# A change to a kernel

A Trainium2 kernel in Tile. Each change is traced through the code before it is run; then its result is given, and at the end why.

## The inputs

From the reference program:

~~~python
D_MODEL = 1024
BATCH = 1
SEQ = 256
DEPTH = 2
N_MIXERS = 2
N_HEADS = 16
HEAD_DIM = D_MODEL // N_HEADS
MOBA_BLOCK = 256
MOBA_TOPK = 3
Q_CHUNK = 32
ROPE_THETA = 10000.0
CONV_WIDTH = 3
D_FF = 2816
RMS_EPS = 1e-6
NEG_INF = -1e30
N_CONV_LAYERS = (DEPTH + 1) // 2
N_ATTN_LAYERS = DEPTH // 2
POOL_WINDOWS = (2, 4, 8, 16)
POOL_GROUP = D_MODEL // 8
POOL_WIDTH = POOL_GROUP * len(POOL_WINDOWS)
SSM_D_INNER = D_MODEL
SSM_HEAD_DIM = 64
SSM_HEADS = SSM_D_INNER // SSM_HEAD_DIM
SSM_GROUPS = 2
SSM_STATE = 128
SSM_CONV = 4
SSM_CHUNK = 128
SSM_CONV_DIM = SSM_D_INNER + 2 * SSM_GROUPS * SSM_STATE
EVEN_IN = POOL_WIDTH + SSM_D_INNER + SSM_CONV_DIM + SSM_HEADS
EVEN_MIX = POOL_WIDTH + SSM_D_INNER
FOX_HEADS = 8
FOX_HEAD_DIM = 64
FOX_WIDTH = FOX_HEADS * FOX_HEAD_DIM
MLA_HEADS = 8
MLA_NOPE = 64
MLA_ROPE = 32
MLA_V = 64
MLA_Q_RANK = 512
MLA_KV_RANK = 256
ODD_IN = 3 * FOX_WIDTH + FOX_HEADS + MLA_Q_RANK + MLA_KV_RANK + MLA_ROPE
ATTN_BLOCK = 128
LN_EPS = 1e-5
def setup_inputs(seed=0):
    out = dict(first_inputs(seed))
    for name, value in second_inputs(seed + 1).items():
        if name != "x":
            out[name + "_2"] = value
    return out
def setup_inputs(seed=0):
    import zlib
    import numpy as np
    out = dict(_drawn_inputs(seed))
    spreads = {}
    factors = {'ffn_norm': 3.149,
     'pool_scale_2': 3.271,
     'conv_b_2': 8.0,
     'q_norm_w_2': 8.0,
     'kv_norm_w_2': 8.0,
     'fgate_b_2': 36.136}
    for name, (base, spread) in spreads.items():
        noise = np.random.default_rng([zlib.crc32(name.encode()), seed]).standard_normal(out[name].shape)
        drawn = base * np.exp(spread * noise) if base else spread * noise
        out[name] = __import__('jax').numpy.asarray(drawn.astype(out[name].dtype))
    for name, factor in factors.items():
        out[name] = (out[name] * factor).astype(out[name].dtype)
    return out
~~~

## The kernel

This version passes the check below. Parts that the changes do not touch are left out, as marked.

~~~python
import math
from contextlib import ExitStack
import numpy as np
import concourse.bass as bass
import concourse.tile as tile
from concourse import mybir
from concourse._compat import with_exitstack
F32 = mybir.dt.float32
F32R = mybir.dt.float32r
AF = mybir.ActivationFunctionType
ALU = mybir.AluOpType
AX = mybir.AxisListType
PSUM = bass.MemoryType.PSUM
P = 128
T = 256
D = 1024
KD = 8
FF = 2816
MF = 22
RMS_EPS = 1e-6
LN_EPS = 1e-5
ALPHA = 4.0 ** 0.25
NEG = -1e30
CHUNK = 2048
PIECE = 1024
NB = 9
LOOK = 8
def _plan():
    pieces = []
    def col(name, ks, c0, w=P):
        pieces.append([(name, k, ((c0, c0 + w),)) for k in ks])
    def ffn_conv(l):
        for m in range(MF):
            col(f"up{l}", range(KD), m * P)
            col(f"up{l}", range(KD), FF + m * P)
    def ffn_glu(l):
        for m in range(MF):
            col(f"gate{l}", range(KD), m * P)
            col(f"lift{l}", range(KD), m * P)
    def down(name):
        for m in range(KD):
            for ks in (range(0, 8), range(8, 16), range(16, 22)):
                col(name, ks, m * P)
    def tok(name, c0, w, kt):
        for k in range(0, kt, 2):
            for half in range(w // 512):
                pieces.append([(name, k + i, ((c0 + half * 512, c0 + half * 512 + 512),)) for i in range(2)])
    for j in range(KD):
        for base in (D, 2 * D, 0):
            col("sc_in", range(KD), base + j * P)
    for m in range(KD):
        col("sc_out", range(KD), m * P)
    ffn_conv(0)
    down("down0")
    tok("qkv", 2 * D, 512, KD)
    for j in range(KD):
        col("qkv", range(KD), j * P)
        col("qkv", range(KD), D + j * P)
        if 2 <= j < 6:
            pieces.append([("qkv", 2 * j - 4 + i, ((2 * D + 512, 3 * D),)) for i in range(2)])
    for m in range(KD):
        col("wo", range(KD), m * P)
    ffn_conv(1)
    down("down1")
    for name in EVEN_ORDER:
        if name[0] == "u":
            pieces.append([("even_in", 2 * int(name[1]) + i, ((0, 512),)) for i in range(2)])
        else:
            col("even_in", range(KD), EVEN_COL[name], 16 if name == "dt" else P)
    pieces.append([("pool", g, ((0, P),)) for g in range(4)])
    for m in range(0, KD, 2):
        pieces.append([("even_out", k, ((i * P, i * P + P),)) for i in (m, m + 1) for k in range(4)])
    for m in range(KD):
        col("even_out", range(4, 12), m * P)
    ffn_glu(0)
    down("down2")
    for c0 in ODD_TILES[:6]:
        col("odd_in", range(KD), c0)
    tok("odd_in", 1024, 512, KD)
    pieces.append([("odd_in", k, ((2312, 2344),) * 3 + ((1536, 1544),)) for k in range(KD)])
    for m in range(0, 4, 2):
        pieces.append([("uq", k, tuple((h * 96, h * 96 + 64) for h in (2 * i, 2 * i + 1)))
                       for i in (m, m + 1) for k in range(4)])
    pieces.append([("uq", k, tuple((h * 96 + 64, h * 96 + 96) for h in range(4 * i, 4 * i + 4)))
                   for i in range(2) for k in range(4)])
    pieces.append([("ukv", k, tuple((h * P, h * P + 64) for h in (2 * i, 2 * i + 1)))
                   for i in range(4) for k in range(2)])
    pieces.append([("ukv", k, tuple((h * P + 64, h * P + P) for h in range(8))) for k in range(2)])
    for c0 in ODD_TILES[6:]:
        col("odd_in", range(KD), c0)
    for m in range(KD):
        col("odd_out", ODD_ORDER, m * P)
    ffn_glu(1)
    down("down3")
    return pieces
EVEN_COL = {}
for _j in range(8):
    EVEN_COL[f"z{_j}"] = 512 + _j * P
for _j in range(12):
    EVEN_COL[f"c{_j}"] = 1536 + _j * P
EVEN_COL["dt"] = 3072
EVEN_ORDER = "z0 z1 z2 c8 c9 c10 dt c11 c0 z3 c1 u0 c2 z4 u1 c3 z5 u2 c4 z6 u3 c5 z7 c6 c7".split()
SEG_AT = (14, 14, 15, 15, 20, 20, 21, 21)
MUL_AT = (16, 17, 18, 19, 22, 24, 26, 27)
SILU_AT = {}
ODD_CQ = [1544 + j * P for j in range(4)]
ODD_CKV = [2056 + j * P for j in range(2)]
ODD_TILES = ODD_CQ + ODD_CKV
ODD_ORDER = (4, 5, 6, 7, 0, 1, 2, 3)
for _j in range(4):
    ODD_TILES = ODD_TILES + [_j * P, 512 + _j * P]
def _width(unit):
    return sum(b - a for a, b in unit[2])
PLAN = _plan()
WIDTHS = [sum(_width(u) for u in piece) for piece in PLAN]
def _chunks():
    out, cur, tot = [], [], 0
    for i, w in enumerate(WIDTHS):
        cap = PIECE if len(out) < 4 else CHUNK
        if cur and tot + w > cap:
            out.append((cur, tot))
            cur, tot = [], 0
        cur.append(i)
        tot += w
    out.append((cur, tot))
    return out
CHUNKS = _chunks()
PARS = [("mix0", 8), ("sc_w0", 8), ("sc_w1", 8), ("sc_w2", 8), ("ffn0", 8), ("mix1", 8), ("ffn1", 8), ("final", 8)]
# ... lines 129 to 138 left out
NPAR = _o
WIN = 2 * P + 16
CSTS = [("ident", P), ("tri", P), ("ones", P), ("cos", T), ("sin", T), ("cos2", T), ("sin2", T), ("rot", P),
# ... lines 142 to 146 left out
NCST = _o
KEEP = COFF["mask"]
LATE = COFF["win"]
@with_exitstack
def _core(ctx: ExitStack, tc: tile.TileContext, ws, xT, par_d, cst_d, out_d, stop=99):
    nc = tc.nc
    PE, ACT, DVE = nc.tensor, nc.scalar, nc.vector
    const = ctx.enter_context(tc.tile_pool(name="const", bufs=1))
    wpool = ctx.enter_context(tc.tile_pool(name="wpool", bufs=1))
    acts = ctx.enter_context(tc.tile_pool(name="acts", bufs=1))
    tmp = ctx.enter_context(tc.tile_pool(name="tmp", bufs=2))
    pp = ctx.enter_context(tc.tile_pool(name="pp", bufs=1, space=PSUM))
    class Stream:
        def __init__(self):
            self.off = self.nload = self.nprep = self.nget = 0
            self.raw, self.made, self.where, self.half = {}, [], {}, []
            for ci, (ids, tot) in enumerate(CHUNKS):
                o = 0
                for i in ids:
                    self.where[i] = (ci, o)
                    o += WIDTHS[i]
        def load(self):
            if self.nload >= len(CHUNKS):
                return
            ids, tot = CHUNKS[self.nload]
            t = wpool.tile([P, CHUNK], F32, name="raw", bufs=3)
            nc.sync.dma_start(t[:, :tot], ws[self.off:self.off + P * tot].rearrange("(p c) -> p c", p=P))
            self.off += P * tot
            self.raw[self.nload] = t
            self.nload += 1
        def prep(self):
            i = self.nprep
            ci, o = self.where[i]
            w = WIDTHS[i]
            raw = self.raw[ci][:, o:o + w]
            hi = wpool.tile([P, PIECE], F32R, name="whi", bufs=NB)
            lo = wpool.tile([P, PIECE], F32R, name="wlo", bufs=NB)
            ACT.activation(hi[:, :w], raw, AF.Copy)
            self.made.append((hi, lo))
            self.half.append((i, ci, raw, hi[:, :w], lo[:, :w]))
            self.nprep += 1
        def low(self):
            for i, ci, raw, hi, lo in self.half:
                DVE.tensor_tensor(lo, raw, hi.bitcast(F32), op=ALU.subtract)
                if i == CHUNKS[ci][0][-1]:
                    del self.raw[ci]
                    self.load()
            self.half = []
        def high(self, most=1, ahead=LOOK):
            while most > 0 and self.nprep < min(self.nget + ahead, len(PLAN)):
                self.prep()
                most -= 1
        def fill(self, most=1, ahead=LOOK):
            self.high(most, ahead)
            self.low()
        def get(self, *names):
            i = self.nget
            assert PLAN[i][0][0] in names, (i, PLAN[i][0], names)
            self.fill(1, 1)
            hi, lo = self.made[i]
            self.made[i] = None
            self.nget += 1
            units, o = [], 0
            for u in PLAN[i]:
                w = _width(u)
                units.append((hi[:, o:o + w], lo[:, o:o + w]))
                o += w
            return units
    W = Stream()
    par = const.tile([P, NPAR], F32, name="par")
    cst = const.tile([P, KEEP], F32, name="cst")
    def pc(name, j=0, n=1):
        return par[:, POFF[name] + j:POFF[name] + j + n]
    def cc(name, a=0, b=None):
        w = dict(CSTS)[name]
        return cst[:, COFF[name] + a:COFF[name] + (w if b is None else b)]
    x = [acts.tile([P, T], F32, name=f"x{k}") for k in range(KD)]
    nc.sync.dma_start(par[:, 0:64], par_d[:, 0:64])
    for k in range(KD):
        nc.sync.dma_start(x[k], xT[:, k, :])
        if k == 1:
            W.load()
        if k == 5:
            W.load()
    W.load()
    nc.sync.dma_start(cst, cst_d[:, :KEEP])
    nc.gpsimd.dma_start(par[:, 64:NPAR], par_d[:, 64:NPAR])
    eps_r = const.tile([P, 1], F32, name="eps_r")
    eps_l = const.tile([P, 1], F32, name="eps_l")
    one1 = const.tile([P, 1], F32, name="one1")
    dummy = const.tile([P, 1], F32, name="dummy")
    DVE.memset(eps_r, RMS_EPS)
    DVE.memset(eps_l, LN_EPS)
    DVE.memset(one1, 1.0)
    identr = const.tile([P, P], F32R, name="identr")
    maskr = const.tile([P, 3 * P], F32R, name="maskr")
    maskTr = const.tile([P, 3 * P], F32R, name="maskTr")
    sel16r = const.tile([P, 16], F32R, name="sel16r")
    sel8r = const.tile([P, 8], F32R, name="sel8r")
    def consts_late():
        t = wpool.tile([P, CHUNK], F32, name="raw", bufs=3)
        nc.sync.dma_start(t[:, :LATE - KEEP], cst_d[:, KEEP:LATE])
        ACT.activation(identr, cc("ident"), AF.Copy)
        for n, d in (("mask", maskr), ("maskT", maskTr), ("sel16", sel16r), ("sel8", sel8r)):
            ACT.activation(d, t[:, COFF[n] - KEEP:COFF[n] - KEEP + dict(CSTS)[n]], AF.Copy)
    def bank():
        return pp.tile([P, 512], F32, name="ps", bufs=8)
    def t256(name="cv", bufs=4):
        return tmp.tile([P, T], F32, name=name, bufs=bufs)
    def mm3(out, wunit, op, start, stop):
        wh, wl = wunit
        xh, xl = op
        PE.matmul(out, lhsT=wh, rhs=xh, start=start, stop=False)
        PE.matmul(out, lhsT=wh, rhs=xl, start=False, stop=False)
        PE.matmul(out, lhsT=wl, rhs=xh, start=False, stop=stop)
    def tt(out, a, b, op=ALU.mult):
        DVE.tensor_tensor(out, a, b, op=op)
    def stt(out, a, s, b, op0, op1):
        DVE.scalar_tensor_tensor(out, a, s, b, op0=op0, op1=op1)
    def split(src, hi, lo, scale=None):
        if scale is None:
            ACT.activation(hi, src, AF.Copy)
            tt(lo, src, hi.bitcast(F32), ALU.subtract)
        else:
            ACT.activation(hi, src, AF.Copy, scale=scale)
            stt(lo, src, scale, hi.bitcast(F32), ALU.mult, ALU.subtract)
    def table(f, after):
        ACT.activation(dummy, after[:, 0:1], f, scale=0.0)
    def bcast(cols, n, name):
        dg = tmp.tile([P, 4, P], F32, name="diag", bufs=1)[:, :n, :]
        tt(dg, cc("ident").unsqueeze(1).to_broadcast([P, n, P]), cols.unsqueeze(2).to_broadcast([P, n, P]))
        ps = bank()
        def go():
            PE.matmul(ps[:, :n * P], lhsT=cc("ones"), rhs=dg.rearrange("p a b -> p (a b)"), start=True, stop=True)
            outs = []
            for i in range(n // 2):
                o = t256(f"bc_{name}{i}", 1)
                if i:
                    DVE.tensor_copy(o, ps[:, i * T:(i + 1) * T])
                else:
                    ACT.activation(o, ps[:, i * T:(i + 1) * T], AF.Copy)
                outs.append(o)
            return outs
        return go
    def colsum(ps, i, terms):
        for t in range(2):
            for n, a in enumerate(terms):
                PE.matmul(ps[:, 2 * i + t:2 * i + t + 1], lhsT=a[:, t * P:(t + 1) * P], rhs=one1,
                          start=n == 0, stop=n == len(terms) - 1)
    def small(name, n=2):
        return tmp.tile([P, n], F32, name=name, bufs=1)
    def rstd(out, var, eps):
        n = var.shape[1]
        sd, t = small("sd", n), small("sdt", n)
        ACT.activation(sd, var, AF.Sqrt, bias=eps)
        DVE.tensor_scalar(var, var, scalar1=eps, scalar2=-0.5, op0=ALU.add, op1=ALU.mult)
        DVE.reciprocal(out, sd)
        tt(t, out, out)
        tt(t, t, var)
        stt(out, t, 1.5, out, ALU.add, ALU.mult)
    def pairs(pool, name, n, w=T):
        return [(pool.tile([P, w], F32R, name=f"{name}h{k}"), pool.tile([P, w], F32R, name=f"{name}l{k}")) for k in range(n)]
    class Rms:
        lift_at = 4
        cols = T
        def __init__(self, g, keep=False):
            self.g, self.keep, self.sq = g, keep, {}
            self.full = pairs(acts, "xg", KD, T + 2)
            self.xg = [(h[:, :T], l[:, :T]) for h, l in self.full]
            self.op = self.xg
        def high(self, k):
            ACT.activation(self.xg[k][0], x[k], AF.Copy, scale=pc(self.g, k))
            self.sq[k] = t256("sq", 3)
            ACT.activation(self.sq[k], x[k], AF.Square)
        def mid(self, k):
            pass
        def low(self, k):
            stt(self.xg[k][1], x[k], pc(self.g, k), self.xg[k][0].bitcast(F32), ALU.mult, ALU.subtract)
            sq = self.sq.pop(k)
            if k == 0:
                self.acc = t256("sacc", 1)
                self.first = sq
            elif k == 1:
                tt(self.acc, self.first, sq, ALU.add)
            elif k < KD - 1:
                tt(self.acc, self.acc, sq, ALU.add)
            else:
                self.last = sq
        def stats(self):
            ps = bank()
            colsum(ps, 0, [self.acc, self.last])
            self.rcol, var = small("rcol"), small("lvar")
            DVE.tensor_scalar(var, ps[:, 0:2], scalar1=1.0 / D, scalar2=None, op0=ALU.mult)
            rstd(self.rcol, var, eps_r)
            self.go = bcast(self.rcol, 2, "r")
        def spread(self):
            self.rb, = self.go()
        def norm(self, k):
            y = x[k] if self.keep else t256()
            stt(y, x[k], pc(self.g, k), self.rb, ALU.mult, ALU.mult)
            split(y, *self.op[k])
        def lift(self, ps, out):
            tt(out, ps[:, :T], self.rb)
    class Ln:
        lift_at = 8
        cols = T + 2
        def __init__(self, g, last=False):
            self.g, self.last_one, self.sq = g, last, {}
            self.first = self.accz = self.accq = None
            if not last:
                self.full = pairs(acts, "xg", KD, T + 2)
                self.op = [(h[:, :T], l[:, :T]) for h, l in self.full]
                for k in range(KD):
                    h, l = (a[:, T:] for a in self.full[k])
                    gb = par[:, POFF[g] + 2 * k:POFF[g] + 2 * k + 2]
                    ACT.activation(h, gb, AF.Copy)
                    tt(l, gb, h.bitcast(F32), ALU.subtract)
        def add(self, k, ps, scaled=False):
            self.scaled = scaled
            if k < 3:
# ... lines 367 to 370 left out
                if k == 2:
                    cps = bank()
                    colsum(cps, 0, [x[0], x[1]])
                    col = small("ccol")
                    ACT.activation(col, cps[:, 0:2], AF.Copy, scale=1.0 / T)
                    self.go = bcast(col, 2, "c")
                return
            if k == 3:
                self.cb, = self.go()
                self.shift(k)
            tt(x[k], x[k], ps, ALU.add)
            self.high(k)
            if k + 1 < KD:
                self.shift(k + 1)
        def shift(self, k):
            if self.scaled:
                tt(x[k], x[k], self.cb, ALU.subtract)
            else:
                stt(x[k], x[k], ALPHA, self.cb, ALU.mult, ALU.subtract)
        def mid(self, k):
            if 3 <= k < 6:
                tt(x[k - 3], x[k - 3], self.cb, ALU.subtract)
                self.high(k - 3)
        def low(self, k):
            if k >= 3:
                self.use(k)
            if 3 <= k < 6:
                self.use(k - 3)
        def high(self, k):
            if not self.last_one:
                ACT.activation(self.full[k][0][:, :T], x[k], AF.Copy, scale=pc(self.g, 2 * k))
            self.sq[k] = t256("sq", 3)
            ACT.activation(self.sq[k], x[k], AF.Square)
# ... lines 404 to 419 left out
        def stats(self):
            ps = bank()
            colsum(ps, 0, [self.accz, x[KD - 1]])
            colsum(ps, 1, [self.accq, self.last])
            m, m2, var, rc = small("lm"), small("lm2"), small("lvar"), small("lrc", 4)
            DVE.tensor_scalar(m, ps[:, 0:2], scalar1=1.0 / D, scalar2=None, op0=ALU.mult)
            tt(m2, m, m)
            stt(var, ps[:, 2:4], 1.0 / D, m2, ALU.mult, ALU.subtract)
            DVE.tensor_scalar(var, var, scalar1=0.0, scalar2=None, op0=ALU.max)
            rstd(rc[:, 0:2], var, eps_l)
            stt(rc[:, 2:4], m, -1.0, rc[:, 0:2], ALU.mult, ALU.mult)
            self.go = bcast(rc, 4, "l")
        def spread(self):
            self.rb, self.mb = self.go()
        def norm(self, k):
            a = t256()
            tt(a, x[k], self.rb)
            tt(a, a, self.mb, ALU.add)
            if self.last_one:
                ACT.activation(x[k], a, AF.Identity, scale=pc(self.g, 2 * k), bias=pc(self.g, 2 * k + 1))
                nc.sync.dma_start(out_d[:, k, :], x[k])
                return
            h, l = self.op[k]
            ACT.activation(h, a, AF.Identity, scale=pc(self.g, 2 * k), bias=pc(self.g, 2 * k + 1))
            ACT.activation(x[k], a, AF.Identity, scale=pc(self.g, 2 * k), bias=pc(self.g, 2 * k + 1))
            tt(l, x[k], h.bitcast(F32), ALU.subtract)
        def lift(self, ps, out):
            wb = tmp.tile([P, 2], F32, name="wb", bufs=2)
            DVE.tensor_copy(wb, ps[:, T:T + 2])
            tt(out, ps[:, :T], self.rb)
            stt(out, self.mb, wb[:, 0:1], out, ALU.mult, ALU.add)
            DVE.tensor_scalar(out, out, scalar1=wb[:, 1:2], scalar2=None, op0=ALU.add)
    late = [None]
    def run(f):
        if f is not None:
            f()
    def step(evac, i, src, fill=1):
        have = W.nprep - W.nget
        if fill and have < 3:
            W.fill(1)
        if fill:
            W.high(fill + (have < LOOK - 1 and i % 3 == 0))
        part = evac(i, src) or ()
        a, b, c, d = (tuple(part) + (None,) * 4)[:4]
        old = late[0] or (None, None)
        run(a)
        run(old[0])
        run(b)
        W.low()
        run(old[1])
        late[0] = (c, d)
    def flush():
        old = late[0] or (None, None)
        late[0] = None
        run(old[0])
        run(old[1])
    def block(got, op, cols=T, hook=None, banks=None, at=0):
        pss = [bank() for _ in got] if banks is None else banks
        n = len(op)
        for k in range(n):
            for m, us in enumerate(got):
                mm3(pss[m][:, at:at + cols], us[k], op[k], k == 0, k == n - 1)
            if hook is not None:
                hook(k)
        return pss
    def seam(names, nm, evac, g0=3, g1=3, at=(1, 3)):
        def hook(k):
            if k == at[0]:
                nm.stats()
            if k == at[1]:
                nm.spread()
        pss = block([W.get(*names) for _ in range(g0)], [(h[:, :nm.cols], l[:, :nm.cols]) for h, l in nm.full], nm.cols, hook)
        lifted = []
        for k in range(KD):
            if k == nm.lift_at:
                for m in range(g0):
                    lifted.append(t256())
                    nm.lift(pss[m], lifted[m])
            nm.norm(k)
        if nm.lift_at >= KD:
            for m in range(g0):
                lifted.append(t256())
                nm.lift(pss[m], lifted[m])
        pss = block([W.get(*names) for _ in range(g1)], nm.op)
        for m in range(g0):
            step(evac, m, lifted[m])
        for m in range(g1):
            step(evac, g0 + m, pss[m][:, :T])
        return g0 + g1
    def proj(names, i0, n, op, evac, pieces=1, hook=None, pre=None):
        kt = len(op)
        for i in range(i0, i0 + n):
            ps = bank()
            k = 0
            for p in range(pieces):
                for u in W.get(*names):
                    mm3(ps[:u[0].shape[1], :T], u, op[k], k == 0, k == kt - 1)
                    k += 1
                if p < pieces - 1:
                    W.fill(2 if p else 1)
            run(pre)
            step(evac, i, ps[:, :T])
            if hook is not None:
                hook(i)
    def group(names, i0, n, op, evac, hook=None):
        pss = block([W.get(*names) for _ in range(n)], op, hook=hook)
        for m in range(n):
            step(evac, i0 + m, pss[m][:, :T])
    def residual(nm):
        def evac(m, ps):
            def a():
                if m == KD - 2:
                    table(AF.Sqrt, x[m - 2])
                if isinstance(nm, Ln):
                    nm.add(m, ps)
                else:
                    tt(x[m], x[m], ps, ALU.add)
                    nm.high(m)
            return a, lambda: nm.mid(m), lambda: nm.low(m)
        return evac
    def ffn_pool(f):
        def go(l, nm, nxt):
            with tc.tile_pool(name="ffn", bufs=1) as fp:
                f(pairs(fp, "hid", MF), l, nm, nxt)
        return go
    @ffn_pool
    def ffn_conv(hid, l, nm, nxt):
        hold = {}
        def evac(i, src):
            m, up = divmod(i, 2)
            j = m + MF * up
            c = t256()
            def a():
                ACT.activation(c, src, AF.Copy, scale=pc(f"fw{l}2", j))
                stt(c[:, 1:], src[:, :T - 1], pc(f"fw{l}1", j), c[:, 1:], ALU.mult, ALU.add)
            def b():
                stt(c[:, 2:], src[:, :T - 2], pc(f"fw{l}0", j), c[:, 2:], ALU.mult, ALU.add)
            def silu():
                s = t256("sg", 2)
                ACT.activation(s, c, AF.Silu)
                hold[m] = s
            def mult():
                tt(c, c, hold.pop(m))
            return (a, b, mult, lambda: split(c, *hid[m])) if up else (a, b, silu, None)
        n = seam([f"up{l}"], nm, evac)
        proj([f"up{l}"], n, 2 * MF - n, nm.op, evac)
        flush()
        proj([f"down{l}"], 0, KD, hid, residual(nxt), pieces=3)
        flush()
    @ffn_pool
    def ffn_glu(hid, l, nm, nxt):
        hold = {}
        def evac(i, src):
            m, up = divmod(i, 2)
            if not up:
                def a():
                    s = t256("sg", 2)
                    ACT.activation(s, src, AF.Silu)
                    hold[m] = s
                return a,
            c = t256()
            return lambda: tt(c, src, hold.pop(m)), None, None, lambda: split(c, *hid[m])
        names = [f"gate{l}", f"lift{l}"]
        n = seam(names, nm, evac, g0=5, g1=3, at=(2, 4))
        proj(names, n, 2 * MF - n, nm.op, evac)
        flush()
        proj([f"down{2 + l}"], 0, KD, hid, residual(nxt), pieces=3)
        flush()
    def finish_with_x():
        for k in range(KD):
            nc.sync.dma_start(out_d[:, k, :], x[k])
    table(AF.Sqrt, one1)
    W.fill(1)
    n0 = Rms("mix0")
    for k in range(KD):
        n0.high(k)
        n0.low(k)
        if k in (1, 3, 5):
            W.fill(1)
    W.fill(2)
    consts_late()
    with tc.tile_pool(name="sc", bufs=1) as sp:
        sco = pairs(sp, "sco", KD)
        hold = {}
        def sc_evac(i, src):
            j, part = divmod(i, 3)
            if part == 0:
                c = t256()
                hold["c"] = c
                return lambda: ACT.activation(c, src, AF.Copy),
            if part == 1:
                c = hold.pop("c")
                y = t256("sg", 2)
                hold["y"] = y
                def a():
                    tt(c, c, src)
                    ACT.activation(y, c, AF.Copy, scale=pc("sc_w2", j))
                def c1():
                    stt(y[:, 1:], c[:, :T - 1], pc("sc_w1", j), y[:, 1:], ALU.mult, ALU.add)
                    stt(y[:, 2:], c[:, :T - 2], pc("sc_w0", j), y[:, 2:], ALU.mult, ALU.add)
                return a, None, c1
            y = hold.pop("y")
            return None, lambda: tt(y, y, src), None, lambda: split(y, *sco[j])
        n = seam(["sc_in"], n0, sc_evac)
        proj(["sc_in"], n, 24 - n, n0.op, sc_evac)
        flush()
        n1 = Rms("ffn0")
        proj(["sc_out"], 0, KD, sco, residual(n1))
        flush()
    if stop == 1:
        return finish_with_x()
    n2 = Rms("mix1")
    ffn_conv(0, n1, n2)
    if stop == 2:
        return finish_with_x()
    def scores(q, k, j, extra):
        sc = [bank() for _ in range(2)]
        n = len(q)
        for h in range(2):
            PE.matmul(sc[h][:, :3 * P], lhsT=identr, rhs=maskr, start=True, stop=False)
            if extra is not None:
                extra(sc[h][:, :3 * P], 2 * j + h)
        for i in range(n):
            for c, qt, kt in ((0, 0, 0), (1, 1, 0), (2, 1, 1)):
                for h in range(2):
                    (qa, q0, rows), (ka, k0, _) = q[i][h], k[i][h]
                    PE.matmul(sc[h][:, c * P:(c + 1) * P], lhsT=qa[q0:q0 + rows, qt * P:(qt + 1) * P],
                              rhs=ka[k0:k0 + rows, kt * P:(kt + 1) * P], start=False, stop=i == n - 1 and c == 2)
        return sc
    class Heads:
        def __init__(self, pool, o, lag=(3, 2, 1, 1)):
            self.pool, self.o, self.lag = pool, o, lag
            self.tick = 0
            self.todo = []
        def put(self, rank, f, lag):
            self.todo.append((self.tick + lag, rank, len(self.todo), f))
        def odd(self, f, lag=1):
            self.put(4, f, lag)
        def pre(self):
            now = [t for t in self.todo if t[1] == 0 and t[0] <= self.tick + 1]
            self.todo = [t for t in self.todo if t not in now]
            for t in now:
                t[3]()
        def go(self, *_):
            self.pre()
            self.tick += 1
            due = sorted((t for t in self.todo if t[0] <= self.tick), key=lambda t: (t[1], t[0], t[2]))
            now, ranks = [], set()
            for t in due:
                if t[1] not in ranks:
                    ranks.add(t[1])
                    now.append(t)
            self.todo = [t for t in self.todo if t not in now]
            for t in now:
                t[3]()
        def all(self):
            while self.todo:
                self.go()
        def add(self, j, oj, v, q, k, scale, extra=None, fq=None):
            pool = self.pool
            def sc():
                ps = scores(q, k, j, extra)
                mx, nmx, sm = (tmp.tile([P, 4], F32, name=n, bufs=2) for n in ("mx", "nmx", "smx"))
# ... lines 683 to 691 left out
                p = pool.tile([P, 2, 3 * P], F32, name="p", bufs=3)
# ... lines 693 to 696 left out
                def nrm():
                    DVE.reciprocal(sm, sm)
                    for h in range(2):
                        DVE.tensor_scalar(p[:, h, 0:P], p[:, h, 0:P], scalar1=sm[:, h:h + 1], scalar2=None, op0=ALU.mult)
                        DVE.tensor_scalar(p[:, h, P:3 * P], p[:, h, P:3 * P], scalar1=sm[:, 2 + h:3 + h], scalar2=None, op0=ALU.mult)
                    self.put(1, tr, 1 + self.lag[2])
                def tr():
                    pts = []
                    for h in range(2):
# ... lines 706 to 708 left out
                        pt = pool.tile([P, 3 * P], F32, name="pt", bufs=4)
# ... lines 710 to 716 left out
            def pv(pts):
                ps = bank()
                cs = [slice((2 * j + h) * 64, (2 * j + h) * 64 + 64) for h in range(2)]
                rows = [slice(64 * h, 64 * h + 64) for h in range(2)]
                for h in range(2):
                    PE.matmul(ps[rows[h], 0:P], lhsT=v[:, 0, cs[h]], rhs=pts[h][:, 0:P], start=True, stop=True)
                for h in range(2):
                    PE.matmul(ps[rows[h], P:T], lhsT=v[:, 0, cs[h]], rhs=pts[h][:, P:T], start=True, stop=False)
                for h in range(2):
                    PE.matmul(ps[rows[h], P:T], lhsT=v[:, 1, cs[h]], rhs=pts[h][:, T:3 * P], start=False, stop=True)
                split(ps[:, :T], *self.o[oj])
            self.put(3, sc, self.lag[0])
    with tc.tile_pool(name="att1", bufs=1) as ap:
        cosr = ap.tile([P, T], F32, name="cosr")
        sinr = ap.tile([P, T], F32, name="sinr")
        v = ap.tile([P, 2, D], F32, name="v")
# ... lines 733 to 736 left out
        def rope_evac(j, src):
            src = src.rearrange("p (a b) -> p a b", a=2)
            sw = ap.tile([P, 2, T], F32, name="sw", bufs=1)
            qk = ap.tile([P, 2, T], F32, name="qk", bufs=4)
            def a():
                for r0, r1 in ((0, 32), (32, 0), (64, 96), (96, 64)):
                    ACT.activation(sw[r0:r0 + 32], src[r1:r1 + 32], AF.Copy)
                tt(qk, src, cs2)
            def b():
                tt(sw, sw, sn2)
                tt(qk, qk, sw, ALU.add)
                if j == KD - 1:
                    hq.lag = (2, 2, 1, 1)
                hq.add(j, j, v, *([[(qk[:, n], 64 * h, 64) for h in range(2)]] for n in range(2)), 0.125)
            return a, b
        def values(us, half, kk, pss):
            for i in range(2):
                k = kk + i
# ... lines 755 to 766 left out
        pss = [bank() for _ in range(2)]
# ... lines 768 to 770 left out
        pss = [bank() for _ in range(2)]
# ... lines 772 to 802 left out
    def soft(out, xx, shape, name, op, op1):
        G = nc.gpsimd
        a, e, z, z2, q = (tmp.tile(shape, F32, name=name + c, bufs=1) for c in "aezyq")
# ... lines 806 to 818 left out
    def spread_cols(dup, c, n):
        G = nc.gpsimd
        G.memset(dup, 0.0)
        G.tensor_copy(dup[:, :, 0:n], c)
        G.tensor_copy(dup[:, :, 32:32 + n], c)
    def cumulate(dup, c, n, pool, name, blocks):
# ... lines 825 to 828 left out
        rows = pool.tile([P, 3 * P], F32R, name=name + "r")
        full = tmp.tile([P, T], F32R, name="cumf", tag="sg", bufs=2)
# ... lines 831 to 838 left out
        cols = pool.tile([P, 2, n], F32, name=name + "c")
        DVE.tensor_copy(cols.rearrange("p a b -> p (a b)"), cps[:, :2 * n])
        return rows, cols
    def to_tokens(rows, n, at):
        ps = bank()
        for t in range(2):
            PE.transpose(ps[:, t * n:(t + 1) * n], rows[at:at + n, t * P:(t + 1) * P], cc("ident")[at:at + n, at:at + n])
        return ps[:, :2 * n].rearrange("p (t h) -> p t h", t=2)
    with tc.tile_pool(name="even", bufs=1) as ep:
        bc = [ep.tile([P, T], F32, name=f"bc{i}") for i in range(4)]
        xs = [ep.tile([P, T], F32, name=f"xs{i}") for i in range(8)]
        zs = [ep.tile([P, T], F32, name=f"zs{i}") for i in range(8)]
        po = pairs(ep, "po", 4)
        xdt = ep.tile([P, 2, D], F32, name="xdt")
        cbt = [ep.tile([P, 3 * P], F32, name=f"cbt{g}") for g in range(2)]
        dt, da = (ep.tile([P, 2, 16], F32, name=n) for n in ("dt", "da"))
        aneg = ep.tile([P, 16], F32, name="aneg")
        duw = ep.tile([P, 2, P], F32, name="duw")
        win = ep.tile([P, 4 * WIN], F32, name="win")
        nc.sync.dma_start(win, cst_d[:, LATE:])
        def conv_evac(j, src):
            c = bc[j - 8] if j >= 8 else xs[j]
            def a():
                ACT.activation(c, src, AF.Identity, scale=pc("cw3", j), bias=pc("cb", j))
                for s, wn in ((1, "cw2"), (2, "cw1"), (3, "cw0")):
                    stt(c[:, s:], src[:, :T - s], pc(wn, j), c[:, s:], ALU.mult, ALU.add)
            return a, None, None if j in SILU_AT else lambda: ACT.activation(c, c, AF.Silu)
        dtr = tmp.tile([P, 2, 16], F32, name="dtr", bufs=1)
        def dt_evac(_, src):
            dtf = t256()
            def c():
                tt(dtr, to_tokens(dtf, 16, 0), pc("dt_bias", 0, 16).unsqueeze(1).to_broadcast([P, 2, 16]), ALU.add)
                ACT.activation(aneg, pc("a_log", 0, 16), AF.Exp)
                soft(dt, dtr, [P, 2, 16], "sp", ALU.max, ALU.add)
            return lambda: ACT.activation(dtf[:16], src[:16], AF.Copy), None, c
        def in_evac(n, src):
            name = EVEN_ORDER[n]
            if name == "dt":
                return dt_evac(0, src)
            j = int(name[1:])
            if name[0] == "z":
                return lambda: ACT.activation(zs[j], src, AF.Silu),
            return conv_evac(j, src)
        def xdt_of(j):
            def f():
                ps = bank()
                for t in range(2):
                    PE.transpose(ps[:, t * P:(t + 1) * P], xs[j][:, t * P:(t + 1) * P], cc("ident"))
                tt(xdt[:, :, j * P:(j + 1) * P].rearrange("p t (h c) -> p t h c", h=2),
                   ps[:, :T].rearrange("p (t h c) -> p t h c", t=2, h=2),
                   dt[:, :, 2 * j:2 * j + 2].unsqueeze(3).to_broadcast([P, 2, 2, 64]))
            return f
        def cb_of(g):
            def f():
                ps = bank()
                bmt, cmt = bc[g], bc[2 + g]
                PE.matmul(ps[:, 0:T], lhsT=bmt[:, 0:P], rhs=cmt, start=True, stop=True)
                PE.matmul(ps[:, T:3 * P], lhsT=bmt[:, P:T], rhs=cmt[:, P:T], start=True, stop=True)
                ACT.activation(cbt[g], ps[:, :3 * P], AF.Copy)
            return f
        cum = {}
        def decay():
            stt(da, dt, -1.0, aneg.unsqueeze(1).to_broadcast([P, 2, 16]), ALU.mult, ALU.mult)
            dup = duw
            cum["dup"] = dup
            spread_cols(dup, da, 16)
        def running():
            cum["rows"], cum["cols"] = cumulate(cum["dup"], da, 16, ep, "ss", ((0, 0, T), (T, P, T)))
            cum["neg"] = ep.tile([P, 2, 16], F32, name="ssn")
            DVE.tensor_scalar(cum["neg"], cum["cols"], scalar1=-1.0, scalar2=None, op0=ALU.mult)
# ... lines 909 to 911 left out
        def ssd(j):
            g = j // 4
            mts = []
            def seg():
                for h in (2 * j, 2 * j + 1):
                    ps = bank()
                    lh = sel16r[:, h:h + 1].to_broadcast([P, P])
                    PE.matmul(ps[:, :3 * P], lhsT=identr, rhs=maskTr, start=True, stop=False)
                    PE.matmul(ps[:, :3 * P], lhsT=lh, rhs=cum["rows"], start=False, stop=True)
                    e = ep.tile([P, 3 * P], F32, name="ee", bufs=5)
                    ACT.activation(e[:, 0:T], ps[:, 0:T], AF.Exp, bias=cum["neg"][:, 0, h:h + 1])
                    ACT.activation(e[:, T:3 * P], ps[:, T:3 * P], AF.Exp, bias=cum["neg"][:, 1, h:h + 1])
                    mts.append(e)
            def mul():
                for e in mts:
                    tt(e, e, cbt[g])
            def ydot():
# ... lines 929 to 937 left out
                y = ep.tile([P, T], F32, name="yt", bufs=2)
                ys[j] = y
                stt(y, xs[j], pc("d_skip", j), ps[:, :T], ALU.mult, ALU.add)
            def gated():
                y = ys.pop(j)
                tt(y, y, zs[j])
                h = ep.tile([P, T], F32R, name=f"yoh{j}", tag=f"xs{j}")
                l = ep.tile([P, T], F32R, name=f"yol{j}", tag=f"zs{j}")
# ... lines 946 to 959 left out
        def u_part(kk):
# ... lines 961 to 968 left out
            if kk == 3:
                us_["u"] = [[ep.tile([P, T], F32, name=f"u{t}{i}", tag=f"bc{2 * t + i}") for i in range(2)] for t in range(2)]
# ... lines 971 to 973 left out
        def pool_of(g):
            def f():
                ps = bank()
                u0, u1 = (us_["u"][t][g // 2][:, g % 2 * P:g % 2 * P + P] for t in range(2))
                m = win[:, g * WIN:(g + 1) * WIN]
                PE.matmul(ps[:, 0:P], lhsT=u0, rhs=m[:, 0:P], start=True, stop=True)
                PE.matmul(ps[:, P:T], lhsT=u1, rhs=m[:, P + 16:], start=True, stop=False)
                PE.matmul(ps[:, P:P + 16], lhsT=u0, rhs=m[:, P:P + 16], start=False, stop=True)
                split(ps[:, :T], *po[g])
            return f
        sd_ = [ssd(j) for j in range(8)]
        jobs = {}
        def at(name, f, n=0):
            jobs.setdefault(EVEN_ORDER.index(name) + n, []).append(f)
        at("c11", cb_of(0), 3)
# ... lines 989 to 998 left out
        for j in range(8):
            for f, n in zip(sd_[j], (SEG_AT[j], MUL_AT[j], MUL_AT[j] + 1, MUL_AT[j] + 2)):
                jobs.setdefault(n, []).append(f)
        def hook(i):
            for f in jobs.get(i, ()):
                f()
# ... lines 1005 to 1020 left out
        def pooled_evac(i, ps):
            def c():
                for n in range(2):
                    stt(x[2 * i + n], x[2 * i + n], ALPHA, ps[:, n * T:(n + 1) * T], ALU.mult, ALU.add)
            return None, None, c
# ... lines 1026 to 1037 left out
        def out_stats():
            ps = bank()
            colsum(ps, 0, [yacc, gate["last"]])
            rcol, var = small("rcol"), small("lvar")
            DVE.tensor_scalar(var, ps[:, 0:2], scalar1=1.0 / D, scalar2=None, op0=ALU.mult)
            rstd(rcol, var, eps_r)
            ev["go"] = bcast(rcol, 2, "r")
        def out_evac(m, ps):
            t = t256()
            def a():
                tt(t, ps, ev["rb"])
                n5.add(m, t, scaled=True)
            return a, lambda: n5.mid(m), lambda: n5.low(m)
        def stats_hook(k):
            if k == 3:
                out_stats()
        table(AF.Sqrt, yacc)
        G5 = 3
        pss = block([W.get("even_out") for _ in range(G5)], yo, hook=stats_hook)
# ... lines 1057 to 1071 left out
    with tc.tile_pool(name="odd", bufs=1) as ap:
        vf, vm = (ap.tile([P, 2, 512], F32, name=n) for n in ("vf", "vm"))
        krr = ap.tile([P, T], F32, name="krr")
        qr = [ap.tile([P, T], F32, name=f"qr{i}") for i in range(2)]
        qn = [ap.tile([P, T], F32, name=f"qn{i}") for i in range(4)]
        kn = [ap.tile([P, T], F32, name=f"kn{i}") for i in range(4)]
# ... lines 1078 to 1081 left out
        def lat_evac(i, src):
            nm = "q" if i < 4 else "k"
            def a():
                split(src, *o[i], scale=pc("q_norm", i) if i < 4 else pc("kv_norm", i - 4))
                sq = t256("sq", 3)
                ACT.activation(sq, src, AF.Square)
                if i in (0, 4):
                    lat["first"] = sq
                elif i in (1, 5):
                    lat["acc" + nm] = t256({"q": "sacc", "k": "zacc"}[nm], 1)
                    tt(lat["acc" + nm], lat["first"], sq, ALU.add)
                else:
                    tt(lat["acc" + nm], lat["acc" + nm], sq, ALU.add)
            def stat():
# ... lines 1096 to 1098 left out
                rc = ap.tile([P, 2], F32, name="rc" + nm)
# ... lines 1100 to 1104 left out
                def fin():
                    lat["rb" + nm], = go()
                hq.odd(fin, 3)
            return a, None, (lambda: hq.odd(stat, 2)) if i in (3, 5) else None
        def rotate(src, dst):
            r = bank()
            PE.matmul(r[:, :T], lhsT=cc("rot"), rhs=src, start=True, stop=True)
            t = t256("sg", 2)
            tt(t, r[:, :T], cc("sin2"))
            tt(dst, src, cc("cos2"))
            tt(dst, dst, t, ALU.add)
        flr = tmp.tile([P, 2, 8], F32, name="flr", bufs=1)
        lf = ap.tile([P, 2, 8], F32, name="lf")
        def kr_evac(i, src):
            raw, fl = t256(), t256()
            def a():
                ACT.activation(raw[0:96], src[0:96], AF.Copy)
                ACT.activation(raw[96:P], src[0:32], AF.Copy)
                ACT.activation(fl[96:104], src[96:104], AF.Copy)
                hq.odd(lambda: rotate(raw, krr), 2)
                hq.odd(forget, 2)
            def forget():
                tt(flr, to_tokens(fl, 8, 96), pc("fgate_b", 0, 8).unsqueeze(1).to_broadcast([P, 2, 8]), ALU.add)
                soft(lf, flr, [P, 2, 8], "ls", ALU.min, ALU.subtract)
                hq.odd(lambda: spread_cols(cum["dup"], lf, 8), 3)
                hq.odd(do_cum, 8)
            return a,
        fcol = ap.tile([P, 4, 4], F32, name="fcol")
        def do_cum():
            cum["rows"], cols = cumulate(cum["dup"], lf, 8, ap, "fx", ((0, 0, P), (P, 0, T)))
            for t in range(2):
                DVE.tensor_copy(fcol[:, :, 2 * t:2 * t + 2], cols[:, t, :].rearrange("p (j h) -> p j h", h=2))
        cum["dup"] = ap.tile([P, 2, P], F32, name="fxd")
        n = seam(["odd_in"], n6, lat_evac, g0=3, g1=3)
        flush()
        def fox_extra(out, h):
            PE.matmul(out, lhsT=sel8r[:, h:h + 1].to_broadcast([P, P]), rhs=cum["rows"], start=False, stop=False)
        def fox_evac(i, src):
            j, isk = divmod(i, 2)
            q = ap.tile([P, T], F32, name="qkr", bufs=4)
            def a():
                ACT.activation(q, src, AF.Copy)
                qk[i] = q
                if isk:
                    hq.add(j, j, vf, *([[(qk[2 * j + n], 64 * h, 64) for h in range(2)]] for n in range(2)), 0.125,
                           extra=fox_extra, fq=lambda j: fcol[:, j, :])
            return a,
# ... lines 1152 to 1227 left out
def _stream(inp):
    w = _weights(inp)
    out = []
    for ids, _ in CHUNKS:
        cols = [w[name][k * P:(k + 1) * P, a:b] for i in ids for name, k, rs in PLAN[i] for a, b in rs]
        out.append(np.concatenate(cols, axis=1).ravel())
    return np.concatenate(out)
def _params(inp):
    def cols(v):
        return np.ascontiguousarray(v.reshape(-1, P).T)
    def rows(v):
        return np.broadcast_to(v.reshape(1, -1), (P, v.size))
# ... lines 1240 to 1266 left out
    low = np.where(i[None, :] <= i[:, None], f(0), f(NEG))
# ... lines 1268 to 1271 left out
    def table(half):
        inv = np.power(f(10000.0), -(np.arange(half, dtype=f) / f(half)))
        ang = pos.astype(f)[None, :] * inv[i % half][:, None]
        return np.cos(ang).astype(f), np.sin(ang).astype(f)
# ... lines 1276 to 1300 left out
def _arrays(inputs):
    inp = {k: np.asarray(v) for k, v in inputs.items()}
    xT = np.ascontiguousarray(inp["x"][0].T.reshape(KD, P, T).transpose(1, 0, 2))
    return {"ws": _stream(inp), "xT": xT, "par": np.ascontiguousarray(_params(inp)), "cst": np.ascontiguousarray(_constants())}
def kernel(**inputs):
# ... lines 1306 to 1309 left out
    for name, a in _arrays(inputs).items():
        arrays[f"in_{name}"] = a
        args.append(nc.dram_tensor(f"in_{name}", a.shape, mybir.dt.from_np(a.dtype), kind="ExternalInput").ap())
    out = nc.dram_tensor("out_0", (P, KD, T), F32, kind="ExternalOutput").ap()
# ... lines 1314 to 1316 left out
    got = r.results[0]["out_0"]
    return np.ascontiguousarray(got.transpose(1, 0, 2).reshape(D, T).T)[None]
~~~

## The check

Each version is built for the chip and then run in the instruction-level simulator with its race detector on. The run must end, and the outputs must be finite and agree with the reference within bounds. A version can fail by a data race, a semaphore race, a deadlock, NaN or inf, wrong values, a read of memory that it has not written, or a refusal by the build. The simulator fills memory that was never written with NaN and refuses most reads of bytes that still belong to an earlier tile. Tile gives a tile its slot at its first write; tiles of one tag take their slots in the order in which the code first writes them, while other ready work may be reordered; a deadlock over slots is found when the kernel is built.

## Change 1, to the kernel above

~~~diff
--- before.py
+++ after.py
@@ -45,9 +45,10 @@
         for k in range(0, kt, 2):
             for half in range(w // 512):
                 pieces.append([(name, k + i, ((c0 + half * 512, c0 + half * 512 + 512),)) for i in range(2)])
-    for j in range(KD):
-        for base in (D, 2 * D, 0):
-            col("sc_in", range(KD), base + j * P)
+    for k in range(0, KD, 2):
+        pieces.append([("sc_in", k + i, tuple((c0, c0 + P) for c0 in SC_TILES[:SC0])) for i in range(2)])
+    for c0 in SC_TILES[SC0:]:
+        col("sc_in", range(KD), c0)
     for m in range(KD):
         col("sc_out", range(KD), m * P)
     ffn_conv(0)
@@ -93,6 +94,8 @@
     ffn_glu(1)
     down("down3")
     return pieces
+SC0 = 4
+SC_TILES = [base + j * P for j in range(KD) for base in (D, 2 * D, 0)]
 EVEN_COL = {}
 for _j in range(8):
     EVEN_COL[f"z{_j}"] = 512 + _j * P
@@ -116,7 +119,7 @@
 def _chunks():
     out, cur, tot = [], [], 0
     for i, w in enumerate(WIDTHS):
-        cap = PIECE if len(out) < 4 else CHUNK
+        cap = PIECE if len(out) < 6 else CHUNK
         if cur and tot + w > cap:
             out.append((cur, tot))
             cur, tot = [], 0
@@ -224,13 +227,10 @@
     nc.sync.dma_start(par[:, 0:64], par_d[:, 0:64])
     for k in range(KD):
         nc.sync.dma_start(x[k], xT[:, k, :])
-        if k == 1:
+        if k in (1, 4, 7):
             W.load()
-        if k == 5:
-            W.load()
-    W.load()
     nc.sync.dma_start(cst, cst_d[:, :KEEP])
-    nc.gpsimd.dma_start(par[:, 64:NPAR], par_d[:, 64:NPAR])
+    nc.sync.dma_start(par[:, 64:NPAR], par_d[:, 64:NPAR])
     eps_r = const.tile([P, 1], F32, name="eps_r")
     eps_l = const.tile([P, 1], F32, name="eps_l")
     one1 = const.tile([P, 1], F32, name="one1")
@@ -310,19 +310,24 @@
         lift_at = 4
         cols = T
         def __init__(self, g, keep=False):
-            self.g, self.keep, self.sq = g, keep, {}
+            self.g, self.keep, self.sq, self.terms = g, keep, {}, None
             self.full = pairs(acts, "xg", KD, T + 2)
             self.xg = [(h[:, :T], l[:, :T]) for h, l in self.full]
             self.op = self.xg
-        def high(self, k):
+        def high(self, k, sq=None):
             ACT.activation(self.xg[k][0], x[k], AF.Copy, scale=pc(self.g, k))
-            self.sq[k] = t256("sq", 3)
-            ACT.activation(self.sq[k], x[k], AF.Square)
+            self.sq[k] = sq or t256("sq", 3)
+            if sq is not None and k % 2:
+                tt(sq, x[k], x[k])
+            else:
+                ACT.activation(self.sq[k], x[k], AF.Square)
         def mid(self, k):
             pass
         def low(self, k):
             stt(self.xg[k][1], x[k], pc(self.g, k), self.xg[k][0].bitcast(F32), ALU.mult, ALU.subtract)
             sq = self.sq.pop(k)
+            if self.terms:
+                return
             if k == 0:
                 self.acc = t256("sacc", 1)
                 self.first = sq
@@ -334,7 +339,7 @@
                 self.last = sq
         def stats(self):
             ps = bank()
-            colsum(ps, 0, [self.acc, self.last])
+            colsum(ps, 0, self.terms or [self.acc, self.last])
             self.rcol, var = small("rcol"), small("lvar")
             DVE.tensor_scalar(var, ps[:, 0:2], scalar1=1.0 / D, scalar2=None, op0=ALU.mult)
             rstd(self.rcol, var, eps_r)
@@ -482,13 +487,14 @@
             if hook is not None:
                 hook(k)
         return pss
-    def seam(names, nm, evac, g0=3, g1=3, at=(1, 3)):
+    def seam(names, nm, evac, g0=3, g1=3, at=(1, 3), got=None):
         def hook(k):
             if k == at[0]:
                 nm.stats()
             if k == at[1]:
                 nm.spread()
-        pss = block([W.get(*names) for _ in range(g0)], [(h[:, :nm.cols], l[:, :nm.cols]) for h, l in nm.full], nm.cols, hook)
+        got = got or [W.get(*names) for _ in range(g0)]
+        pss = block(got, [(h[:, :nm.cols], l[:, :nm.cols]) for h, l in nm.full], nm.cols, hook)
         lifted = []
         for k in range(KD):
             if k == nm.lift_at:
@@ -589,16 +595,18 @@
         for k in range(KD):
             nc.sync.dma_start(out_d[:, k, :], x[k])
     table(AF.Sqrt, one1)
-    W.fill(1)
     n0 = Rms("mix0")
-    for k in range(KD):
-        n0.high(k)
-        n0.low(k)
-        if k in (1, 3, 5):
-            W.fill(1)
-    W.fill(2)
-    consts_late()
     with tc.tile_pool(name="sc", bufs=1) as sp:
+        got = []
+        n0.terms = [sp.tile([P, T], F32, name=f"sq{k}") for k in range(KD)]
+        for k in range(KD):
+            n0.high(k, n0.terms[k])
+            n0.low(k)
+            if k % 2:
+                W.fill(1)
+                got += W.get("sc_in")
+        got = [[tuple(a[:, m * P:(m + 1) * P] for a in u) for u in got] for m in range(SC0)]
+        W.fill(2)
         sco = pairs(sp, "sco", KD)
         hold = {}
         def sc_evac(i, src):
@@ -620,7 +628,8 @@
                 return a, None, c1
             y = hold.pop("y")
             return None, lambda: tt(y, y, src), None, lambda: split(y, *sco[j])
-        n = seam(["sc_in"], n0, sc_evac)
+        n = seam(["sc_in"], n0, sc_evac, g0=SC0, g1=3, at=(6, 7), got=got)
+        consts_late()
         proj(["sc_in"], n, 24 - n, n0.op, sc_evac)
         flush()
         n1 = Rms("ffn0")
~~~

### Trace

1. The hunks, in order.
- `_plan`: the first four `sc_in` column tiles become four pieces of two k-units, each unit 4×128 wide; the other 20 tiles stay as `col` pieces.
- `SC0 = 4` and `SC_TILES` are new, defined before `PLAN = _plan()` runs.
- `_chunks`: the first six chunks, not four, are capped at `PIECE`; this touches tag `raw` (bufs=3).
- Start: `W.load()` at k = 1, 4, 7; the `par[:, 64:NPAR]` DMA moves from GpSimd to Sync.
- `Rms`: new `terms`; `high` takes a given `sq` and squares on DVE for odd k; `low` returns early; `stats` sums `terms` in PSUM tag `ps`.
- `seam`: optional `got`.
- Main body: eight tiles `sq0..sq7` in pool `sc`; four early `W.get`; `got` is regrouped.
- The first `seam` gets `g0=4, g1=3, at=(6, 7)`; `consts_late()` moves behind it (tag `raw`, `identr`, masks).

2. Do plan and consumer agree? Each new piece is 2 × 4 × 128 = 1024 = `PIECE` wide, so it fits `whi`/`wlo`. `SC_TILES` lists (D, 2D, 0) + j·128 for each j, the old order that `divmod(i, 3)` in `sc_evac` expects. `_stream` concatenates unit by unit, then range by range, so unit k holds tiles 0..3 side by side. `got += W.get("sc_in")` at k = 1, 3, 5, 7 gives units 0..7 in order, and `a[:, m * P:(m + 1) * P]` yields `got[m][k]`, a [128,128] pair, as `us[k]` in `block` needs. Count: 4 + 3 + (24 − 7 = 17) gets equals 4 + 20 pieces. The layout matches.

3. Does `prep` always find `self.raw[ci]`? Chunks 0..5 hold one piece each; from chunk 6, two. Loads 0, 1, 2 are traced at the start.
- k=1: `fill(1)` preps piece 0, `low` deletes chunk 0 and loads 3; `get` preps nothing (nprep 1, limit 1), nget=1.
- k=3, 5, 7: pieces 1, 2, 3, loading chunks 4, 5, 6.
- `W.fill(2)`: pieces 4, 5 (chunks 4, 5), loading 7 and 8.
- g1 gets: 4 and 5 are ready; 6 is prepped from chunk 6.
- Seven `step` calls: have=0 at the first, `W.fill(1)` preps 7 and loads 9, `high(2)` preps 8, 9 from chunk 7, `W.low()` loads 10. Later steps prep at most three pieces with three chunks held. No lookup misses.

4. Slots of `whi`/`wlo`, nine each. Pieces 0..6 take seven before their matmuls; pieces 7, 8 take the last two; piece 9 waits for piece 0, released by the g0 matmuls traced earlier. With `LOOK` = 8, piece n+9 is prepped only when nget ≥ n+2, so the matmuls of piece n are already traced. That holds.

5. Can the moved `consts_late` deadlock on `raw`? After the seven steps nprep reaches at most 7 + 8 = 15 (pieces 0..14). Running it: step 0 ends at 10; step 1 (have 3) 11; step 2 12; step 3 (have 5 < 7, i%3==0) 14; step 4 15; then capped. Chunk 6 = pieces 6, 7; 7 = 8, 9; 8 = 10, 11; 9 = 12, 13; 10 = 14, 15. Chunks 10, 11, 12 are traced as loaded, so the fourth `raw` tile `t` needs chunk 10's slot. That is released by the `prep` and `low` of piece 15, traced later in `proj`. Those need a `whi`/`wlo` slot from piece 6 (matmuls already traced) and chunk 10's data, none of which depends on `t`. The ACT copies from `t` are traced before that `prep`, but Tile reorders ready work, and they write tags `maskr` etc., not `whi`. Chunk 13's load follows `t` in tag order and needs the next slot to come free: `t`'s, freed by its ACT copies, or chunk 11's, freed by pieces 16, 17, whose slots come from pieces 7, 8; those matmuls need only banks released by evacuations. No cycle forms.

6. Who reads the late constants first? `identr` and `maskr` are read in `scores`, `maskTr` and `sel16r` in `ssd`, `sel8r` in `fox_extra`, all traced after the `sc` block. `bcast` reads `cc("ident")` and `cc("ones")` from `cst`, whose DMA stays at the start. No read precedes its write.

7. PSUM banks, eight of tag `ps`. g0 takes four, written first at k=0. `stats` at k=6 takes the fifth, `bcast` the sixth, written in `spread` at k=7. At `lift_at` = 4 the four g0 banks are read into `cv` tiles. The g1 block needs three: two are free, the third is freed by the stats read or a lift. Each group owns its bank, so the matmuls inserted between k=6 and k=7 clear no open group's bits.

8. `colsum` over eight terms. Column 0 runs n = 0..7 with `start` at n=0, then column 1 starts. The Trainium skill, "PSUM — Partial Sum Buffer", states that a start clears the written-bits of the bank but not the data; column 0's group is finished, so its sum survives. Both columns are read by `ps[:, 0:2]`. All eight `sq{k}` are written in the loop, by ACT for even k and by `tt(sq, x[k], x[k])` for odd k; both DVE inputs start at partition 0, fp32 SBUF. Operand types equal the earlier `acc` terms. `self.terms or [...]` short-circuits, so the unset `self.acc` is never touched, and other `Rms` objects keep `terms = None`. `sq or t256(...)` takes the truth value of a tile object; the Trainium skill does not say how that evaluates.

9. Does tag `cv` (bufs=4) run out? For k = 0..3, `norm` takes `y` tiles and `split` releases them. At k=4, `lifted` takes four tiles: L0..L3, each written by `tt(out, ps[:, :T], self.rb)`. All four slots are then held. `nm.norm(4)` calls `t256()` for `y4` (`keep` is False) and needs a fifth. The old g0=3 left one free. The `g0=5` seams use `Ln`, with `lift_at = 8`, where no norm follows.

10. What releases a lifted tile? L0's only reader is `sc_evac(0)`: `c = t256()`, then `ACT.activation(c, src, AF.Copy)`. That writes `c`, also of tag `cv`, first written after `y4..y7` in code order, so it cannot get a slot ahead of them, and none is free anyway. L1's reader is `tt(c, c, src)`, which needs `c`. L2's reader is `tt(y, y, src)`, where `y` comes from `ACT.activation(y, c, ...)`, again behind `c`. L3 (part 0, j=1) copies into another new `cv` tile. Every release needs a `cv` slot, and all four belong to L0..L3. The cycle is `y4` → release of L0 → `c` → slot after `y4`.

11. Remaining places. The `sq` tiles add 8 KiB per partition to pool `sc` (16 KiB of `sco`), far below the 44 KiB of pool `ffn`. The `par` DMA is fp32 to fp32 with no cast, legal on Sync, and Tile orders its readers. `_params` and `_constants` are partly left out and unchanged.

12. Weighing. Layout, stream bookkeeping, banks and constants close. The slot cycle on `cv` in steps 9 and 10 is certain on every schedule and would be found at build time; no earlier refusal follows from the printed lines. The forecast is a deadlock over the four `cv` slots in the first `seam`.

Verdict before the run: it deadlocks (chance of passing: 4 in 100).

### Result

The version deadlocked.

~~~text
DeadlockException: Deadlock detected!
Tile cv_371 (needed by I-372, InstTensorScalarPtr from kernel.py::265) is waiting for a slot of tag 'cv' (without tag= or offset=, a tile's tag is its name) of pool 'tmp' (bufs=4); all of that tag's slots are held by cv_363, cv_365, cv_367, cv_369.
Tile whi_503 (needed by I-505, InstActivation from kernel.py::187) is waiting for a slot of tag 'whi' (without tag= or offset=, a tile's tag is its name) of pool 'wpool' (bufs=9); all of that tag's slots are held by whi_185, whi_188, whi_387, whi_466, whi_472, whi_475, whi_484, whi_491, whi_500.
Tile ps_702 (needed by I-703, InstMatmult from kernel.py::259) is waiting for a slot of tag 'ps' (without tag= or offset=, a tile's tag is its name) of pool 'pp' (bufs=8); all of that tag's slots are held by ps_391, ps_392, ps_393, ps_535, ps_569, ps_601, ps_636, ps_668.
Tile raw_510 (needed by I-511, InstDMACopy from kernel.py::176) is waiting for a slot of tag 'raw' (without tag= or offset=, a tile's tag is its name) of pool 'wpool' (bufs=3); all of that tag's slots are held by raw_470, raw_482, raw_498.
If the tiles on a line above must be live at the same time, raise bufs= for their tag or give some of them another tag.
  line 1323, in kernel: with tile.TileContext(nc) as tc:
~~~

## Trying a fix

Steps 9 and 10 found this: cv_363, cv_365, cv_367 and cv_369 are the four lifted tiles, and cv_371 is `y4`. The whi, ps and raw lines likely wait behind it. The lifted tiles need slots outside `cv`; pool `sc` has room, while a larger `cv` costs every phase.

~~~diff
--- before.py
+++ after.py
@@ -488,5 +488,5 @@
                 hook(k)
         return pss
-    def seam(names, nm, evac, g0=3, g1=3, at=(1, 3), got=None):
+    def seam(names, nm, evac, g0=3, g1=3, at=(1, 3), got=None, lifts=None):
         def hook(k):
             if k == at[0]:
@@ -500,5 +500,5 @@
             if k == nm.lift_at:
                 for m in range(g0):
-                    lifted.append(t256())
+                    lifted.append(lifts[m] if lifts else t256())
                     nm.lift(pss[m], lifted[m])
             nm.norm(k)
@@ -629,5 +629,6 @@
             y = hold.pop("y")
             return None, lambda: tt(y, y, src), None, lambda: split(y, *sco[j])
-        n = seam(["sc_in"], n0, sc_evac, g0=SC0, g1=3, at=(6, 7), got=got)
+        lifts = [sp.tile([P, T], F32, name=f"lf{m}") for m in range(SC0)]
+        n = seam(["sc_in"], n0, sc_evac, g0=SC0, g1=3, at=(6, 7), got=got, lifts=lifts)
         consts_late()
         proj(["sc_in"], n, 24 - n, n0.op, sc_evac)
~~~

The four lifted tiles get one slot each in pool `sc`, so `y4..y7` and then `c` find free `cv` slots. The pool grows by 4 KiB to 28 KiB per partition, below the 44 KiB of `ffn`. Banks, `sg` and the stream keep their counts. The remaining risk is a second fault behind the first, chiefly the late `raw` tile of `consts_late`, whose release comes from work traced after it; step 5 finds no cycle there. Chance of passing: 87 in 100.

The patched version passed the check.

The run confirms that the four `cv` slots were the fault and that the late `raw` tile in `consts_late` closes no cycle; the patched version was not run on a chip. That late tile is itself released by the copies in `consts_late()`; what work traced after it frees is the slot that it waits for, chunk 10's. The patch cures the fault and keeps the whole change, for 4 KiB per partition in pool `sc`.

## Why change 1 failed

Tiles of one tag that live together need that many slots; the message states this rule, and the count comes from the code. A slot held by a tile whose reader must first write another tile of the same tag cannot be freed while no slot of the tag is left for that other tile. In the kernel before the change the same lines lifted three tiles, which left one `cv` slot for the norms to take in turn and then for `c`.

On a chip. The build stops while the instructions are being ordered, so no program exists and nothing reaches a chip.

The trace in hindsight. Step 9 decided it, and step 10 closed the cycle. Step 7 holds: two banks were never taken, and the `stats` and `bcast` banks are released before `norm(0)`, which reads `self.rb` and which the first g1 matmuls follow, so the g1 block gets its three banks without waiting for a lift. The doubt in step 8 about `sq or t256("sq", 3)` is settled: tracing went through, and the patched version keeps the line. Step 5's finding of no cycle on `raw` stands, since the patched version keeps `consts_late()` behind `seam`. No second fault showed, and the verdict rested on no left-out line.

To carry over. When a change raises the number of tiles of one tag held at once, as `g0` does for the lifted tiles, count the live tiles against `bufs` at the next first write of a tile of that tag, and check whether the readers that release them need a slot of the same tag.
